# A change to a kernel

A Trainium2 kernel in raw Bass. Each change is traced through the code before it is run; then its result is given, and at the end why.

## The inputs

From the reference program:

~~~python
D_MODEL = 1024
BATCH = 1
SEQ = 2048
DEPTH = 2
N_META = 16
BLOCK = 128
ROPE_THETA = 10000.0
NORM_EPS = 1e-6
NEG_INF = -1e30
A_HEADS = 16
A_KV_HEADS = 2
A_HEAD_DIM = D_MODEL // A_HEADS
A_GROUP = A_HEADS // A_KV_HEADS
A_WINDOW = 128
A_Q_W = A_HEADS * A_HEAD_DIM
A_KV_W = A_KV_HEADS * A_HEAD_DIM
A_QKV = A_Q_W + 2 * A_KV_W
B_HEADS = 16
B_NOPE = 64
B_ROPE = 32
B_V = 64
B_Q_RANK = D_MODEL // 4
B_KV_RANK = D_MODEL // 8
B_IN = B_Q_RANK + B_KV_RANK + B_ROPE
N_GROUPS = 4
EXPERTS_PER_GROUP = 8
N_EXPERTS = N_GROUPS * EXPERTS_PER_GROUP
TOP_K = 2
D_EXPERT = D_MODEL // 4
MOE_BLOCK = 128
N_A_LAYERS = (DEPTH + 1) // 2
N_B_LAYERS = DEPTH // 2
kernel_name = "hybrid_swa_sink_mla_hier_moe_meta"
_drawn_inputs = setup_inputs
def setup_inputs(seed: int = 0) -> dict:
    key = jax.random.key(seed)
    ks = iter(jax.random.split(key, 32))
    f32 = jnp.float32
    def nrm(shape):
        return jax.random.normal(next(ks), shape, f32)
    def dense(shape, fan_in):
        return nrm(shape) * (fan_in ** -0.5)
    def gain(shape):
        return 1.0 + 0.02 * nrm(shape)
    return {
        "x": nrm((BATCH, SEQ, D_MODEL)),
        "meta_tokens": nrm((N_META, D_MODEL)),
        "attn_norm": gain((DEPTH, D_MODEL)),
        "ffn_norm": gain((DEPTH, D_MODEL)),
        "final_norm": gain((D_MODEL,)),
        "a_w_qkv": dense((N_A_LAYERS, D_MODEL, A_QKV), D_MODEL),
        "a_b_qkv": 0.02 * nrm((N_A_LAYERS, A_QKV)),
        "a_sinks": 0.5 * nrm((N_A_LAYERS, A_HEADS)),
        "a_w_o": dense((N_A_LAYERS, A_Q_W, D_MODEL), A_Q_W),
        "a_b_o": 0.02 * nrm((N_A_LAYERS, D_MODEL)),
        "b_w_in": dense((N_B_LAYERS, D_MODEL, B_IN), D_MODEL),
        "b_q_norm": gain((N_B_LAYERS, B_Q_RANK)),
        "b_kv_norm": gain((N_B_LAYERS, B_KV_RANK)),
        "b_w_uq": dense((N_B_LAYERS, B_Q_RANK, B_HEADS * (B_NOPE + B_ROPE)), B_Q_RANK),
        "b_w_ukv": dense((N_B_LAYERS, B_KV_RANK, B_HEADS * (B_NOPE + B_V)), B_KV_RANK),
        "b_w_o": dense((N_B_LAYERS, B_HEADS * B_V, D_MODEL), B_HEADS * B_V),
        "moe_w_group": dense((DEPTH, D_MODEL, N_GROUPS), D_MODEL),
        "moe_b_group": 0.01 * nrm((DEPTH, N_GROUPS)),
        "moe_w_router": dense((DEPTH, D_MODEL, N_EXPERTS), D_MODEL),
        "moe_b_router": 0.01 * nrm((DEPTH, N_EXPERTS)),
        "moe_w_gate": dense((DEPTH, N_EXPERTS, D_MODEL, D_EXPERT), D_MODEL),
        "moe_w_up": dense((DEPTH, N_EXPERTS, D_MODEL, D_EXPERT), D_MODEL),
        "moe_w_down": dense((DEPTH, N_EXPERTS, D_EXPERT, D_MODEL), D_EXPERT),
    }
def setup_inputs(seed=0):
    import zlib
    import numpy as np
    out = dict(_drawn_inputs(seed))
    spreads = {}
    factors = {'final_norm': 2.877,
     'a_sinks': 6.854,
     'b_q_norm': 5.696,
     'b_kv_norm': 6.176,
     'moe_b_group': 3.599}
    for name, (base, spread) in spreads.items():
        noise = np.random.default_rng([zlib.crc32(name.encode()), seed]).standard_normal(out[name].shape)
        drawn = base * np.exp(spread * noise) if base else spread * noise
        out[name] = __import__('jax').numpy.asarray(drawn.astype(out[name].dtype))
    for name, factor in factors.items():
        out[name] = (out[name] * factor).astype(out[name].dtype)
    return out
~~~

## The kernel

This version passes the check below. Parts that the changes do not touch are left out, as marked.

~~~python
import math
from contextlib import ExitStack
import concourse.bass as bass
import numpy as np
from concourse import mybir
F32 = mybir.dt.float32
F32R = mybir.dt.float32r
BF16 = mybir.dt.bfloat16
I32 = mybir.dt.int32
U32 = mybir.dt.uint32
ALU = mybir.AluOpType
ACT = mybir.ActivationFunctionType
AX = mybir.AxisListType
P = 128
D = 1024
DC = D // P
# ... lines 17 to 32 left out
GROUPS, PER, EXPERTS = 4, 8, 32
FE = D // 4
FC = FE // P
CAP = 160
# ... lines 37 to 41 left out
BEYOND = 2 * KEYS // P
assert CAP > P and BEYOND == EXPERTS
class At:
    def __init__(self, turn, c, unroll=2):
        self.turn, self.c, self.unroll = turn, c, unroll
    def back(self, k):
        return At(self.turn, self.c - k, self.unroll)
# ... lines 49 to 51 left out
    def live(self, total=NT):
        return self.turn is not None or 0 <= self.c < total
    def after(self, k):
        return self.turn is not None or self.c >= k
# ... lines 56 to 59 left out
    def uses(self):
        return self.c // 2 if self.turn is None else self.turn * (self.unroll // 2) + self.c // 2
# ... lines 62 to 65 left out
    def uses4(self):
        return self.c // 4 if self.turn is None else self.turn + self.c // 4
    def count(self, per, more):
        return self.n * per + more
def over_steps(eng, first, last, loop_from, loop_to, body, unroll=2):
    for c in range(first, loop_from):
        body(At(None, c))
    if loop_to > loop_from:
        with eng.Fori(0, (loop_to - loop_from) // unroll) as turn:
            for k in range(unroll):
                body(At(turn, loop_from + k, unroll))
    for c in range(max(loop_to, loop_from), last):
        body(At(None, c))
class Space:
# ... lines 80 to 85 left out
    def sb(self, name, shape, dt=F32):
        return self.ctx.enter_context(self.nc.sbuf_tensor(f"{self.tag}_{name}", shape, dt))
    def ps(self, name, shape, dt=F32):
        return self.ctx.enter_context(self.nc.psum_tensor(f"{self.tag}_{name}", shape, dt))
    def sem(self, name):
        self.taken.append(self.nc.alloc_semaphore(f"{self.tag}_{name}"))
        return self.taken[-1]
    def sems(self, name, k):
        return [self.sem(f"{name}{i}") for i in range(k)]
def rows(t, i):
    if i.turn is None:
        return t[i.c * P:(i.c + 1) * P, :]
    return t[0:t.shape[0] // P * P, :].rearrange("(t p) d -> t p d", p=P)[bass.ds(i.n, 1), :, :].rearrange("a p d -> (a p) d")
def tile_at(i):
    return slice(i.c, i.c + 1) if i.turn is None else bass.ds(i.n, 1)
def bcast(vec, n):
    return vec.rearrange("(a n) -> a n", a=1).to_broadcast([P, n])
def attention_a(nc, io, dram):
    with ExitStack() as ctx:
# ... lines 105 to 112 left out
        ident = s.sb("ident", [P, P])
# ... lines 114 to 116 left out
        half = s.sb("half", [P, 1])
# ... lines 118 to 146 left out
        PRJ = s.ps("PRJ", [P, 512])
        S = s.ps("S", [P, 2, 2, 512])
        PT = s.ps("PT", [P, 2, 512])
        O = s.ps("O", [P, 512])
        consts, early = s.sem("consts"), s.sem("early")
        zeroed = s.sem("zeroed")
# ... lines 153 to 168 left out
        scored = s.sem("scored")
# ... lines 170 to 182 left out
        def live(n):
            return 0 <= n < NT
# ... lines 185 to 188 left out
        with nc.Block() as block:
            @block.sync
            def _(sp):
                sp.dma_start(ident[:, :], io["ident"]).then_inc(early, 16)
                sp.dma_start(gcol[:, :], io["gain_a"]).then_inc(early, 16)
                def load_x(n):
# ... lines 195 to 197 left out
                    if n == 0:
                        sp.wait_ge(zeroed, 1)
# ... lines 200 to 236 left out
            def _(pool):
                nc.gpsimd.memset(x[:, 0, :], 0.0)
                nc.gpsimd.memset(vmeta[:, :, :], 0.0)
                nc.gpsimd.memset(half[:, :], -0.5)
                for part in (k_hi, k_lo):
                    nc.gpsimd.memset(part[:, 0, 0:META + P].bitcast(F32), 0.0)
                pool.drain().then_inc(zeroed, 1)
                pool.wait_ge(consts, 16 * NCONST)
                def norm(n):
# ... lines 246 to 249 left out
                    nc.gpsimd.tensor_scalar(rstd[:, n % 2:n % 2 + 1], ssq[:, n % 2:n % 2 + 1], 1.0 / D, EPS, ALU.mult, ALU.add)
                    pool.drain()
                    nc.gpsimd.tensor_tensor(rstd[:, n % 2:n % 2 + 1], rstd[:, n % 2:n % 2 + 1], half[:, :], ALU.pow).then_inc(rstd_ready, 1)
# ... lines 253 to 275 left out
                for n in range(NT):
# ... lines 277 to 287 left out
                    nc.gpsimd.tensor_tensor(qr[:, 0:QW].rearrange("p (h g d) -> p g h d", g=2, d=HD),
                                            qk[:, n % 2, 0:QW].rearrange("p (g h d) -> p g h d", g=2, d=HD),
                                            rot[:, 0:QW].rearrange("p (g h d) -> p g h d", g=2, d=HD), ALU.add).then_inc(roped, 1)
# ... lines 291 to 294 left out
                    nc.gpsimd.tensor_tensor(qr[:, QW:], qk[:, n % 2, QW:], rot[:, QW:], ALU.add)
# ... lines 296 to 299 left out
            def _(act):
                def high(n, b):
# ... lines 302 to 304 left out
                    nc.scalar.copy(x_hi[:, 4 * b:4 * b + 4, :].rearrange("p c t -> p (c t)"), PRJ[:, :]).then_inc(x_high, 1)
                def square(n):
                    act.wait_ge(x_in[n % 2], 16 * (n // 2 + 1))
                    if n == 0:
                        act.wait_ge(zeroed, 1)
# ... lines 310 to 313 left out
                def raise_q(n, b):
                    act.wait_ge(flipped_qk, 3 * n + 1 + b)
                    if n >= 2:
                        act.wait_ge(scored, PAIRS * (n - 1))
                    nc.scalar.copy(q_hi[:, n % 2, 4 * b:4 * b + 4, :].rearrange("p c t -> p (c t)"), PRJ[:, :]).then_inc(qk_high, 1)
                def raise_k(n):
                    act.wait_ge(flipped_qk, 3 * n + 3)
                    if n == 0:
                        act.wait_ge(zeroed, 1)
                        for r in range(4):
                            nc.scalar.copy(k_hi[:, r, 0:META], PRJ[:, 0:META])
                    if n >= 3:
                        act.wait_ge(scored, PAIRS * (n - 2))
                    nc.scalar.copy(k_hi[:, (n + 1) % 4, META:META + P], PRJ[:, 0:P])
                    nc.scalar.copy(k_hi[:, n % 4, META + P:BAND], PRJ[:, 0:P]).then_inc(qk_high, 1)
# ... lines 329 to 336 left out
                act.wait_ge(early, 32)
# ... lines 338 to 347 left out
                for q in range(NP + 6):
# ... lines 349 to 367 left out
                    if 0 <= u < NP:
                        H, i = divmod(u, 4)
                        if i % 2:
# ... lines 371 to 373 left out
                            nc.scalar.copy(pT[:, u % 3, :], PT[:, 1, :]).then_inc(copied_act, 1)
# ... lines 375 to 377 left out
            def _(dve):
# ... lines 379 to 382 left out
                def add(n, g):
# ... lines 384 to 388 left out
                    last = nc.vector.scalar_tensor_tensor(out=qk[:, n % 2, to], in0=PRJ[:, 0:to.stop - to.start], scalar=r,
                                                          in1=bqkv[:, to], op0=ALU.mult, op1=ALU.add)
                    if g == 2:
                        last = nc.vector.scalar_tensor_tensor(out=v[:, n, :], in0=PRJ[:, KVW:2 * KVW], scalar=r,
                                                              in1=bqkv[:, QW + KVW:QKV], op0=ALU.mult, op1=ALU.add)
# ... lines 394 to 406 left out
                def job(p, k):
# ... lines 408 to 415 left out
                    if k in (2, 4, 7):
                        add(p + 2, {2: 0, 4: 1, 7: 2}[k])
                def denominators(H):
# ... lines 419 to 422 left out
                    nc.vector.tensor_tensor(den[:, H % 2, :], psum_row[:, H % 2, :], sexp[:, H % 2, :], ALU.add).then_inc(totalled, 1)
# ... lines 424 to 431 left out
                dve.wait_ge(early, 32)
# ... lines 433 to 447 left out
                for q in range(NP + 8):
# ... lines 449 to 451 left out
                    if q < NP:
                        H, i = divmod(q, 4)
                        dve.wait_ge(scored, q + 1)
                        if q >= 2:
                            dve.wait_ge(exped, q - 1)
                        for g in range(2):
                            j = 2 * i + g
                            last = nc.vector.tensor_tensor_reduce(out=z[:, q % 2, g, :], in0=S[:, q % 2, g, 0:BAND], in1=mask[:, min(n, 2), :],
                                                                  scale=-A_SCALE, scalar=negsinks[:, 2 * k + g:2 * k + g + 1], op0=ALU.add, op1=ALU.min,
                                                                  accum_out=negmax[:, H % 2, j:j + 1])
                        last.then_inc(masked, 1)
                        if i == 3:
                            dve.drain()
                            nc.vector.tensor_tensor(sarg[:, H % 2, :], psinks[:, 8 * (H % 2):8 * (H % 2) + 8], negmax[:, H % 2, :], ALU.add).then_inc(sink_in, 1)
# ... lines 466 to 482 left out
            def _(pe):
                pe.wait_ge(early, 32)
                def flip_x(n, b):
# ... lines 486 to 489 left out
                    if b == 0:
                        pe.wait_ge(x_in[n % 2], 16 * (n // 2 + 1))
                        if n == 0:
                            pe.wait_ge(zeroed, 1)
                    for c in range(4):
                        last = nc.tensor.transpose(PRJ[:, P * c:P * c + P], x[:, n % 2, 512 * b + P * c:512 * b + P * c + P], ident[:, :])
                    last.then_inc(flipped_x, 1)
                def project(n, g):
                    if g == 0:
                        pe.wait_ge(x_split, 2 * n + 2)
                    elif n >= 1:
# ... lines 501 to 511 left out
                def flip_q(n, b):
# ... lines 513 to 517 left out
                    for c in range(4):
                        last = nc.tensor.transpose(PRJ[:, P * c:P * c + P], qr[:, 512 * b + P * c:512 * b + P * c + P], ident[:, :])
                    last.then_inc(flipped_qk, 1)
                def flip_k(n):
                    pe.wait_ge(roped, 2 * n + 2)
                    pe.wait_ge(qk_low, 3 * n + 2)
                    nc.tensor.transpose(PRJ[:, 0:P], qr[:, QW:], ident[:, :]).then_inc(flipped_qk, 1)
# ... lines 525 to 536 left out
                for q in range(NP + 7):
                    n, k = divmod(q, PAIRS)
                    if q < NP:
                        if k == 0:
                            pe.wait_ge(qk_low, 3 * n + 3)
                            if n == 0:
                                pe.wait_ge(zeroed, 1)
# ... lines 544 to 549 left out
                        last.then_inc(scored, 1)
                    job(n, k)
                    u = q - 6
                    if 0 <= u < NP:
# ... lines 554 to 559 left out
                        for a in range(4):
                            g, b = divmod(a, 2)
                            last = nc.tensor.transpose(PT[:, i % 2, P * a:P * a + P], prob[:, H % 3, i, g, META + P * b:META + P * b + P], ident[:, :])
                        last.then_inc(flipped, 1)
                        if i == 3:
                            pe.wait_ge(scaled, 3 * H + 3)
                            pe.wait_ge(copied_dve, 3 * H + 2)
                            nc.tensor.transpose(PT[:, 0, 0:P], pmeta[:, H % 2, :], ident[:, :]).then_inc(flipped, 1)
                    u = q - 7
                    if 0 <= u < NP:
# ... lines 570 to 577 left out
                        for b in range(2):
                            tile = max(m - 1 + b, 0)
                            for g in range(2):
                                last = nc.tensor.matmul(O[HD * g:HD * g + HD, P * i:P * i + P], v[:, tile, HD * g:HD * g + HD],
                                                        pT[:, u % 3, P * (2 * g + b):P * (2 * g + b) + P],
                                                        start=(i == 0 and b == 0), stop=False, skip_group_check=True)
                        last.then_inc(summed, 1)
                        if i == 3:
# ... lines 586 to 588 left out
                            for a in range(4):
                                last = nc.tensor.matmul(O[:, P * a:P * a + P], vmeta[:, a, :], pmT[:, H % 2, :],
                                                        start=False, stop=True, skip_group_check=True)
                            last.then_inc(summed, 1)
def project_and_route(nc, io, dram, keep, layer):
    with ExitStack() as ctx:
        s = Space(nc, ctx, f"pr{layer}")
        first = layer == 0
        NL = GROUPS + EXPERTS
        skip = 0 if first else 1
        T = NT - skip
# ... lines 600 to 604 left out
        wr = s.sb("wr", [P, DC, NL])
        br = s.sb("br", [P, NL])
        bo = s.sb("bo", [P, D])
        gain = s.sb("gain", [P, D])
        ident = s.sb("ident", [P, P])
        half = s.sb("half", [P, 1])
# ... lines 611 to 617 left out
        info = s.sb("info", [P, NT, 7])
        h = s.sb("h", [P, 2, D])
        hsq = s.sb("hsq", [P, D])
        ssq = s.sb("ssq", [P, 2])
        rstd = s.sb("rstd", [P, 2])
# ... lines 623 to 628 stand in the diff
        gneg = s.sb("gneg", [P, 1])
        gexp = s.sb("gexp", [P, GROUPS])
        gsum = s.sb("gsum", [P, 1])
        gid = s.sb("gid", [P, 2])
# ... lines 633 to 642 left out
        both = s.sb("both", [P, 2, EXPERTS], BF16)
# ... lines 644 to 646 left out
        dest = s.sb("dest", [P, 2])
        desti = s.sb("desti", [P, 2, 2], I32)
        rowi = s.sb("rowi", [P, 2, 2, 2], I32)
        cnt = s.sb("cnt", [P, EXPERTS + 1])
        PR = s.ps("PR", [P, 2, 512])
        TX = s.ps("TX", [P, 2, 512])
        LG = s.ps("LG", [P, 512])
        RK = s.ps("RK", [P, 512])
        consts = s.sem("consts")
        early = s.sem("early")
        NEARLY = 3 if first else 2
        w_in = s.sems("w_in", 4)
        w_high, w_split = s.sem("w_high"), s.sem("w_split")
        NCLEAR = 4 if first else 1
        zeroed = s.sem("zeroed")
# ... lines 662 to 668 left out
        projected = s.sem("projected")
        h_ready = s.sem("h_ready")
        squared = s.sem("squared")
        rstd_ready = s.sem("rstd_ready")
# ... lines 673 to 678 stand in the diff
        emaxed = s.sem("emaxed")
        eexped = s.sem("eexped")
        chosen = s.sem("chosen")
        weighed = s.sem("weighed")
# ... lines 683 to 687 left out
        with nc.Block() as block:
            @block.sync
            def _(sp):
                def weights(c):
                    if c >= 4:
                        sp.wait_ge(w_split, c - 3)
                    if first:
# ... lines 695 to 699 left out
                def lists():
                    sp.wait_ge(zeroed, 1)
                    sp.dma_start(wr[:, :, :].rearrange("p c n -> p (c n)"), io["router"][layer, :, :]).then_inc(consts, 16)
                    sp.dma_start(br[:, 0:GROUPS], bcast(io["moe_b_group"][layer, :], GROUPS)).then_inc(keep["bias_in"], 16)
                    sp.dma_start(br[:, GROUPS:NL], bcast(io["moe_b_router"][layer, :], EXPERTS)).then_inc(keep["bias_in"], 16)
# ... lines 705 to 709 left out
                    if first:
# ... lines 711 to 713 left out
                def load(i):
# ... lines 715 to 720 left out
                    if not first:
                        sp.dma_start(res[:, i.slot, :], rows(part(dram["h"]), i)).then_inc(res_in[i.slot], 16)
                    elif i.turn is None and i.c == 0:
# ... lines 724 to 729 left out
                def step(i):
                    if i.turn is None and i.c == 0:
                        sp.wait_ge(zeroed, 1)
                        load(i)
                        if first:
                            sp.dma_start(bo[:, :], bcast(io["a_b_o"][0, :], D)).then_inc(early, 16)
                        for c in range(4, DC):
                            weights(c)
                        sp.dma_start(gain[:, :], bcast(io["ffn_norm"][layer, :], D)).then_inc(early, 16)
                        sp.dma_start(ident[:, :], io["ident"]).then_inc(early, 16)
# ... lines 740 to 742 left out
                    if i.turn is None and i.c == 0:
# ... lines 744 to 754 left out
            def _(pool):
                nc.gpsimd.memset(half[:, :], -0.5)
                nc.gpsimd.memset(zero[:, :], 0.0)
                nc.gpsimd.memset(free[:, :, 0], ROWS)
# ... lines 759 to 767 stand in the diff
                def step(i):
                    if i.turn is None and i.c == 0 and first:
                        bias(i)
                    if i.live(T):
                        pool.wait_ge(squared, i.count(1, 1))
                        pool.sem_inc(held, 1)
                        nc.gpsimd.tensor_scalar(rstd[:, i.slot:i.slot + 1], ssq[:, i.slot:i.slot + 1], 1.0 / D, EPS, ALU.mult, ALU.add)
                        pool.drain()
                        nc.gpsimd.tensor_tensor(rstd[:, i.slot:i.slot + 1], rstd[:, i.slot:i.slot + 1], half[:, :], ALU.pow).then_inc(rstd_ready, 1)
                    if i.back(-1).live(T) and first:
                        bias(i.back(-1))
                    j = i.back(2)
                    if j.turn is None and j.c == -1:
                        pool.wait_ge(consts, 16 * 5)
                        nc.gpsimd.tensor_copy(run[:, :], base[:, :])
                        pool.drain().then_inc(zeroed, 1)
# ... lines 784 to 794 left out
            def _(act):
                def split(i):
                    for b in range(2):
# ... lines 798 to 801 left out
                        nc.scalar.copy(o_hi[:, i.slot, 4 * b:4 * b + 4, :].rearrange("p c t -> p (c t)"),
                                       o[:, i.slot, 512 * b:512 * b + 512]).then_inc(o_high, 1)
                split(At(None, 0))
                for c in range(DC):
                    act.wait_ge(w_in[c % 4], 16 * (2 if first else 1) * (c // 4 + 1))
                    nc.scalar.copy(wo_hi[:, c, :], wo[:, c % 4, :]).then_inc(w_high, 1)
                def keep_x(j):
# ... lines 809 to 818 stand in the diff
                        act.drain().then_inc(gexped, 1)
                        act.wait_ge(emaxed, k.count(1, 1))
                        nc.scalar.activation(eexp[:, :], emax[:, 0:2], ACT.Exp, bias=eneg[:, :], accum_out=esum[:, :])
                        act.drain().then_inc(eexped, 1)
                    j = i.back(1)
                    if i.live(T) and j.live(T):
                        keep_x(j)
# ... lines 826 to 831 stand in the diff
                        act.drain().then_inc(squared, 1)
                over_steps(act, 0, 2 + T, 4, loop_to, step)
            @block.vector
            def _(dve):
                def low_part(low, whole, high):
# ... lines 837 to 846 left out
                dve.wait_ge(early, 16 * NEARLY)
                def route(j):
                    if j.turn is None and j.c == 0:
                        dve.wait_ge(consts, 16 * 5)
                        dve.wait_ge(keep["bias_in"], 32 * (layer + 1))
                        dve.wait_ge(zeroed, 2)
                    dve.wait_ge(scored, j.count(1, 1))
                    nc.vector.tensor_tensor(lg[:, 0:GROUPS], LG[:, 0:GROUPS], br[:, 0:GROUPS], ALU.add)
                    nc.vector.tensor_tensor(lg[:, 8:8 + EXPERTS], LG[:, GROUPS:NL], br[:, GROUPS:NL], ALU.add)
# ... lines 856 to 880 left out
                    nc.vector.tensor_scalar(eid[:, :], eid[:, :], gid[:, 1:2], None, ALU.add)
# ... lines 882 to 887 left out
                    nc.vector.tensor_tensor(both[:, j.slot, :], hot[:, j.slot, 0, :], hot[:, j.slot, 1, :], ALU.add).then_inc(chosen, 1)
# ... lines 889 to 896 left out
                def place_tile(j):
# ... lines 898 to 901 left out
                    nc.vector.tensor_tensor(place[:, :], RK[:, 0:EXPERTS], run[:, :], ALU.add)
                    nc.vector.tensor_copy(rowi[:, j.slot, :, :].rearrange("p k a -> p (k a)"), about[:, 3:7])
                    dve.drain()
                    for k in range(2):
                        nc.vector.tensor_tensor_reduce(out=junk[:, :], in0=hot[:, j.slot, k, :], in1=place[:, :], scale=1.0, scalar=0.0,
                                                       op0=ALU.mult, op1=ALU.add, accum_out=dest[:, k:k + 1])
                        dve.drain()
                    nc.vector.tensor_tensor(run[:, :], run[:, :], RK[:, EXPERTS:2 * EXPERTS], ALU.add)
                    nc.vector.tensor_tensor(desti[:, j.slot, :], dest[:, :], about[:, 1:3], ALU.add)
                    dve.drain()
                    dve.drain().then_inc(placed, 1)
                def step(i):
# ... lines 914 to 924 left out
                    if i.live(T):
                        for b in range(2):
                            dve.wait_ge(projected, i.count(2, 1 + b))
                            if b == 0:
                                if first:
# ... lines 930 to 934 left out
                            nc.vector.tensor_tensor(h[:, i.slot, 512 * b:512 * b + 512], PR[:, b, :], res[:, i.slot, 512 * b:512 * b + 512],
                                                    ALU.add).then_inc(h_ready, 1)
# ... lines 937 to 941 left out
                nc.vector.tensor_scalar(junk[:, :], cnt[:, 0:EXPERTS], -float(CAP), 0.0, ALU.add, ALU.max)
                dve.drain()
                nc.vector.reduce_sum(cnt[:, EXPERTS:EXPERTS + 1], junk[:, :], AX.X)
                dve.drain()
                nc.vector.tensor_copy(keep["counts"][:, :], cnt[:, :])
# ... lines 947 to 957 stand in the diff
                    w = slice(512 * b, 512 * b + 512)
                    nc.tensor.matmul(PR[:, b, :], o_hi[:, i.slot, c, :], wo_hi[:, c, w], start=(c == 0), stop=False)
                    nc.tensor.matmul(PR[:, b, :], o_hi[:, i.slot, c, :], wo_lo[:, c, w], start=False, stop=False)
                    return nc.tensor.matmul(PR[:, b, :], o_lo[:, i.slot, c, :], wo_hi[:, c, w], start=False, stop=(c == DC - 1))
                pe.wait_ge(o_split, 2)
                for c in range(DC):
                    pe.wait_ge(w_split, c + 1)
                    for b in range(2):
                        last = products(At(None, 0), b, c)
# ... lines 967 to 981 stand in the diff
                    j = i.back(1)
                    if j.live(T):
                        pe.wait_ge(xn_ready, j.count(1, 1))
                        for b in range(2):
                            if j.after(1):
                                pe.wait_ge(copied_x, j.back(1).count(2, 1 + b))
                            for c in range(4 * b, 4 * b + 4):
# ... lines 989 to 997 stand in the diff
                        if k.after(1):
                            pe.wait_ge(placed, k.count(1, 0))
                        nc.tensor.matmul(RK[:, 0:EXPERTS], tri[:, 0:P], both[:, k.slot, :], start=True, stop=True)
                        nc.tensor.matmul(RK[:, EXPERTS:2 * EXPERTS], tri[:, P:2 * P], both[:, k.slot, :], start=True, stop=True).then_inc(ranked, 1)
                    if i.live(T) and j.live(T):
                        logit(j)
                over_steps(pe, 1, 2 + T, 4, loop_to, step)
def experts(nc, io, dram, keep, layer):
    with ExitStack() as ctx:
# ... lines 1007 to 1010 left out
        ident = s.sb("ident", [P, P])
# ... lines 1012 to 1019 left out
        first = s.sb("first", [1, BEYOND])
# ... lines 1021 to 1029 left out
        xT = s.sb("xT", [P, 2, DC, CAP])
# ... lines 1031 to 1035 left out
        T = s.ps("T", [P, 2, 512])
        G = s.ps("G", [P, 2, 512])
        U = s.ps("U", [P, 2, 512])
        Y = s.ps("Y", [P, 2, 512])
        early, consts = s.sem("early"), s.sem("consts")
# ... lines 1041 to 1061 left out
        def pick(t, e):
            return t[e.c] if e.turn is None else t[bass.ds(e.n, 1)].rearrange("a p n -> (a p) n")
        def pick3(t, e):
            return t[e.c] if e.turn is None else t[bass.ds(e.n, 1)].rearrange("a p c n -> (a p) c n")
        with nc.Block() as block:
            @block.sync
            def _(sp):
                def slots_of(e):
                    if e.after(4):
                        sp.wait_ge(listed, e.back(4).count(1, 1))
                    sp.dma_start(slot[:, e.slot4, 0, :], pick(slots[:, 0:P, :], e)).then_inc(slot_in[e.slot4], 16)
                    rest = pick(slots[:, P:CAP, :], e).unsqueeze(0).to_broadcast([QN, REST, 2])
                    sp.dma_start(slot[:, e.slot4, 1, :], rest).then_inc(slot_in[e.slot4], 16)
                def step(e):
                    if e.c == 0 and e.turn is None:
                        slots_of(e)
                        sp.dma_start(quarter[:, :], io["quarter"]).then_inc(early, 16)
                        sp.dma_start(ident[:, :], io["ident"]).then_inc(consts, 16)
# ... lines 1080 to 1090 left out
                    if layer == 1 and (e.c in (2, 3, 4, 5) if e.turn is None else e.c == 6):
                        t = (e.c + 4) if e.turn is None else e.turn
                        at = slice(t, t + 1) if e.turn is None else bass.ds(t, 1)
# ... lines 1094 to 1134 left out
            def _(act):
                def step(e):
                    if e.live(EXPERTS):
                        act.wait_ge(flipped, e.count(3, 1))
                        nc.scalar.copy(xT[:, e.slot, 0:4, 0:P], T[:, e.c % 2, :].rearrange("p (c t) -> p c t", t=P)).then_inc(x_act, 1)
                        act.wait_ge(flipped, e.count(3, 3))
                        nc.scalar.copy(xT[:, e.slot, :, P:CAP].rearrange("p (j k) t -> p k j t", k=DC // QN),
                                       T[:, e.c % 2, 0:P * DC // QN].rearrange("p (k j t) -> p k j t", j=QN, t=REST)).then_inc(x_act, 1)
                    f, g = e.back(1), e.back(2)
                    if g.live(EXPERTS):
# ... lines 1145 to 1147 left out
                        nc.scalar.copy(wd_hi[:, :, :].rearrange("p c f -> p (c f)"), wd[:, g.slot4, :, :].rearrange("p c f -> p (c f)")).then_inc(d_high, 1)
# ... lines 1149 to 1153 left out
                    if g.live(EXPERTS):
# ... lines 1155 to 1157 left out
                        nc.scalar.copy(y[:, g.slot, 0:512], Y[:, g.c % 2, :]).then_inc(y_act, 1)
                        act.wait_ge(downed, g.count(3, 3))
                        nc.scalar.copy(yr[:, g.slot, :], Y[:, g.c % 2, 0:QD4]).then_inc(y_act, 1)
                over_steps(act, 0, 2 + EXPERTS, 4, EXPERTS, step, unroll=4)
            @block.vector
            def _(dve):
                def low_part(low, whole, high):
                    return nc.vector.tensor_tensor(low, whole, high.bitcast(F32), ALU.subtract)
                dve.wait_ge(early, 16)
                def find_sources(e):
# ... lines 1168 to 1171 left out
                    nc.vector.tensor_scalar(grow[:, e.slot4, 1:2], slot[:, e.slot4, 1, 0:1], float(QN), quarter[:, :], ALU.mult, ALU.add)
                    nc.vector.tensor_copy(grow[:, e.slot4, 0:1], slot[:, e.slot4, 0, 0:1])
                    dve.drain().then_inc(sources, 1)
                def find_places(e):
                    if e.after(4):
                        dve.wait_ge(y_out[e.slot], (e.uses - 1) * 32)
                    nc.vector.tensor_scalar(prow[:, e.slot4, 1:2], slot[:, e.slot4, 1, 1:2], float(QN), quarter[:, :], ALU.mult, ALU.add)
# ... lines 1179 to 1184 left out
                def list_beyond(k):
                    counts, listed = keep["counts"][0:1, 0:EXPERTS], keep["extra"]
                    if k == 1:
                        dve.wait_ge(consts, 32)
                        nc.vector.tensor_scalar(limit[:, :], index[:, 0:OVER], float(P), float(CAP), ALU.mult, ALU.add)
# ... lines 1190 to 1209 left out
                    if k == 10:
                        nc.vector.tensor_tensor(ahead[:, :], index[:, 0:BEYOND], ahead[:, :], ALU.subtract)
                        nc.vector.tensor_copy(listed[0:1, 1:1 + BEYOND], whose[:, :])
                        nc.vector.tensor_scalar(first[:, :], whose[:, :], float(STRIDE), float(CAP), ALU.mult, ALU.add)
                        dve.drain()
                        nc.vector.scalar_tensor_tensor(out=listed[0:1, 1 + BEYOND:1 + 2 * BEYOND], in0=ahead[:, :], scalar=float(P), in1=first[:, :],
                                                       op0=ALU.mult, op1=ALU.add)
                    dve.drain()
                def step(e):
                    if e.c == 0 and e.turn is None:
# ... lines 1220 to 1224 left out
                    if e.live(EXPERTS):
                        dve.wait_ge(flipped, e.count(3, 2))
                        nc.vector.tensor_copy(xT[:, e.slot, 4:8, 0:P], T[:, (1 + e.c) % 2, :].rearrange("p (c t) -> p c t", t=P)).then_inc(x_dve, 1)
# ... lines 1228 to 1234 left out
                    if e.turn is None and 1 <= e.c <= 10:
# ... lines 1236 to 1253 left out
            def _(pe):
                pe.wait_ge(consts, 32)
                def step(e):
                    if e.live(EXPERTS):
                        pe.wait_ge(x_in[e.slot4], (e.uses4 + 1) * 16)
                        for b in range(2):
# ... lines 1260 to 1263 left out
                            for c in range(4 * b, 4 * b + 4):
                                last = nc.tensor.transpose(T[:, (b + e.c) % 2, P * (c % 4):P * (c % 4) + P], x[:, e.slot4, P * c:P * c + P], ident[:, :])
# ... lines 1266 to 1268 left out
                        for k in range(DC // QN):
                            last = nc.tensor.transpose(T[:, e.c % 2, P * k:P * k + P], xr[:, e.slot4, P * k:P * k + P], ident[:, :])
                        last.then_inc(flipped, 1)
                    f = e.back(1)
                    if f.live(EXPERTS):
# ... lines 1274 to 1278 left out
                        for w, out in ((wg, G), (wu, U)):
                            for k in range(FC):
                                for c in range(DC):
                                    last = nc.tensor.matmul(out[:, f.slot, CAP * k:CAP * k + CAP], w[:, f.slot4, c, P * k:P * k + P], xT[:, f.slot, c, :],
# ... lines 1283 to 1306 left out
def combine_and_project_b(nc, io, dram, keep):
    with ExitStack() as ctx:
# ... lines 1309 to 1319 left out
        ident = s.sb("ident", [P, P])
        half = s.sb("half", [P, 2])
# ... lines 1322 to 1343 left out
        B = s.ps("B", [P, 8, 512])
# ... lines 1345 to 1373 left out
        def columns(i):
            if i.turn is None:
                return slice(0, META) if i.c == 0 else slice(META + (i.c - 1) * P, META + i.c * P)
            return bass.ds(i.n * P - (P - META), P)
        with nc.Block() as block:
            @block.sync
            def _(sp):
# ... lines 1381 to 1392 left out
                sp.dma_start(ident[:, :], io["ident"]).then_inc(ident_in, 16)
# ... lines 1394 to 1402 left out
                def step(i):
# ... lines 1404 to 1407 left out
                    if j.live():
                        sp.wait_ge(k_act, j.count(1, 1))
                        sp.wait_ge(k_dve, j.count(1, 1))
                        n = META if (j.turn is None and j.c == 0) else P
# ... lines 1412 to 1437 left out
            def _(pool):
                nc.gpsimd.memset(half[:, :], -0.5)
                pool.drain()
                def rope(x, rot, out, i, n):
# ... lines 1442 to 1450 left out
                    nc.gpsimd.tensor_tensor(out, out, rot, ALU.add)
                def step(i):
# ... lines 1453 to 1460 left out
                    if h_next.live():
# ... lines 1462 to 1464 left out
                        nc.gpsimd.tensor_scalar(r, ssq[:, h_next.slot:h_next.slot + 1], 1.0 / D, EPS, ALU.mult, ALU.add)
                        pool.drain()
                        nc.gpsimd.tensor_tensor(r, r, half[:, 0:1], ALU.pow).then_inc(rstd_ready, 1)
                    if i.live():
                        pool.wait_ge(csquared, i.count(1, 1))
                        pool.sem_inc(held, 1)
                        for a, n in ((0, QR), (1, KVR)):
                            nc.gpsimd.tensor_scalar(crstd[:, i.slot, a:a + 1], cssq[:, i.slot, a:a + 1], 1.0 / n, EPS, ALU.mult, ALU.add)
                        pool.drain()
                        nc.gpsimd.tensor_tensor(crstd[:, i.slot, :], crstd[:, i.slot, :], half[:, :], ALU.pow).then_inc(crstd_ready, 1)
# ... lines 1475 to 1482 left out
            def _(act):
                def raise_win():
                    for w in range(2):
                        act.wait_ge(win_in[w], 16)
                        nc.scalar.copy(win_hi[:, 4 * w:4 * w + 4, :].rearrange("p c n -> p (c n)"),
                                       win[:, 4 * w:4 * w + 4, :].rearrange("p c n -> p (c n)")).then_inc(win_high, 1)
                def raise_ups():
                    act.wait_ge(ups_in, 48)
                    nc.scalar.copy(wuv_hi[:, :], wuv[:, :]).then_inc(ups_high, 1)
                    for cc in range(2):
                        nc.scalar.copy(wuq_hi[:, cc, :], wuq[:, cc, :]).then_inc(ups_high, 1)
                def step(i):
                    j = i.back(1)
                    if j.live():
                        act.wait_ge(cT_ready, j.count(1, 1))
                        nc.scalar.copy(cT_hi[:, :, :].rearrange("p c t -> p (c t)"), B[:, 3, 0:3 * P]).then_inc(c_high, 1)
                    if i.live():
                        for b in range(2):
                            act.wait_ge(flipped, i.count(2, 1 + b))
                            nc.scalar.copy(xT_hi[:, 4 * b:4 * b + 4, :].rearrange("p c t -> p (c t)"), B[:, b, :]).then_inc(x_high, 1)
                        if i.turn is None and i.c == 0:
                            raise_win()
                    if j.live():
# ... lines 1506 to 1508 left out
                        nc.scalar.copy(kT[:, j.slot, 0:4, :].rearrange("p c t -> p (c t)"), B[:, 4, :]).then_inc(k_act, 1)
# ... lines 1510 to 1512 left out
                        nc.scalar.copy(v[:, j.slot, 0:512], B[:, 6, :]).then_inc(v_act, 1)
# ... lines 1514 to 1518 left out
                    if i.turn is None and i.c == 0:
                        raise_ups()
                    if i.live():
# ... lines 1522 to 1525 left out
                        nc.scalar.copy(c[:, i.slot, :], B[:, 2, 0:B_IN]).then_inc(c_ready, 1)
# ... lines 1527 to 1531 left out
                    if k.live():
                        for a in (0, 2):
# ... lines 1534 to 1536 left out
                            nc.scalar.copy(qT[:, k.slot, 4 * a:4 * a + 4, :].rearrange("p c t -> p (c t)"), B[0:QD, 4 + a, :]).then_inc(qT_act, 1)
                    if j.live():
                        for a in (0, 2):
                            act.wait_ge(qp, j.count(3, a + 1))
                            nc.scalar.copy(q[:, j.slot, 512 * a:512 * a + 512], B[:, a, :]).then_inc(q_act, 1)
                over_steps(act, -1, 2 + NT, 4, NT - 1, step, unroll=4)
            @block.vector
            def _(dve):
                dve.wait_ge(gain_in, 16)
                def normalise(i):
                    dve.wait_ge(h_in[i.slot], (i.uses + 1) * 16)
                    dve.wait_ge(y_in[i.slot], (i.uses + 1) * 16)
                    for k in range(2):
                        w = keep["weights"][:, :, k][:, tile_at(i)]
                        nc.vector.scalar_tensor_tensor(out=h[:, i.slot, :], in0=y[:, i.slot, k, :], scalar=w, in1=h[:, i.slot, :],
                                                       op0=ALU.mult, op1=ALU.add)
# ... lines 1553 to 1626 left out
            def _(pe):
# ... lines 1628 to 1632 left out
                def step(i):
# ... lines 1634 to 1689 left out
                    if i.live():
# ... lines 1691 to 1696 left out
                        nc.tensor.transpose(B[0:ROPE, 3, 3 * P:4 * P], kpe[:, i.slot, :], ident[:, :]).then_inc(cflipped, 1)
                over_steps(pe, 0, 2 + NT, 4, NT - 1, step, unroll=4)
def attention_b(nc, io, dram):
# ... lines 1700 to 1740 left out
    with ExitStack() as ctx:
        s = Space(nc, ctx, "ab")
        ident = s.sb("ident", [P, P])
# ... lines 1744 to 1756 left out
        S = s.ps("S", [P, 2, 512])
# ... lines 1758 to 1768 left out
        scored = s.sem("scored")
# ... lines 1770 to 1792 left out
        with nc.Block() as block:
            @block.sync
            def _(sp):
                def load(p):
                    b = p % 2
                    if p >= 2:
                        sp.wait_ge(scored, 2 * PU * (p - 1))
# ... lines 1800 to 1818 left out
                sp.dma_start(ident[:, :], io["ident"]).then_inc(consts, 16)
# ... lines 1820 to 1838 left out
            def _(pool):
# ... lines 1840 to 1851 left out
                def add(U):
# ... lines 1853 to 1861 left out
                    else:
                        nc.gpsimd.tensor_tensor(to, to, pT[0:r, U % RING, :, 0:n], ALU.add).then_inc(added, 1)
# ... lines 1864 to 1875 left out
            def _(act):
                def raise_(p, i):
# ... lines 1878 to 1882 left out
                    nc.scalar.copy(hi, lo.bitcast(F32)).then_inc(high, 1)
                for i in range(8):
                    raise_(0, i)
                for U in range(NU):
# ... lines 1887 to 1891 left out
                    for h in range(2):
                        act.wait_ge(scored, 2 * U + h + 1)
# ... lines 1894 to 1940 left out
            def _(pe):
                pe.wait_ge(consts, 16 * 4)
                pe.wait_ge(cleared, 1)
                def score(U):
# ... lines 1945 to 1953 left out
                    for h in range(2):
# ... lines 1955 to 1962 left out
                        last.then_inc(scored, 1)
# ... lines 1964 to 2035 left out
def expert_block(nc, io, dram, layer, e, start):
    with ExitStack() as ctx:
        s = Space(nc, ctx, f"eb{layer}")
        ident = s.sb("ident", [P, P])
# ... lines 2040 to 2044 left out
        xT = s.sb("xT", [P, DC, P])
# ... lines 2046 to 2048 left out
        T = s.ps("T", [P, 2, 512])
# ... lines 2050 to 2057 left out
        with nc.Block() as block:
            @block.sync
            def _(sp):
                sp.dma_start(slot[:, :], dram["slot"][bass.ds(start, P), :]).then_inc(slot_in, 16)
                sp.dma_start(ident[:, :], io["ident"]).then_inc(ident_in, 16)
# ... lines 2063 to 2076 left out
            def _(act):
                for b in range(2):
                    act.wait_ge(flipped, b + 1)
                    nc.scalar.copy(xT[:, 4 * b:4 * b + 4, :].rearrange("p c t -> p (c t)"), T[:, b, :]).then_inc(copied, 1)
# ... lines 2081 to 2083 left out
                nc.scalar.copy(y[:, 0:512], Y[:, 0, :]).then_inc(y_ready, 1)
# ... lines 2085 to 2114 left out
def finish(nc, io, dram, keep, out):
    with ExitStack() as ctx:
        s = Space(nc, ctx, "fi")
        gain = s.sb("gain", [P, D])
        half = s.sb("half", [P, 1])
# ... lines 2120 to 2138 left out
        with nc.Block() as block:
# ... lines 2140 to 2157 left out
            def _(pool):
                nc.gpsimd.memset(half[:, :], -0.5)
                pool.drain()
                for t in range(NB):
# ... lines 2162 to 2165 left out
                    nc.gpsimd.tensor_tensor(r, r, half[:, :], ALU.pow).then_inc(rstd_ready, 1)
# ... lines 2167 to 2280 left out
~~~

## The check

Each version is built for the chip and then run in the instruction-level simulator with its race detector on. The run must end, and the outputs must be finite and agree with the reference within bounds. A version can fail by a data race, a semaphore race, a deadlock, NaN or inf, wrong values, a read of memory that it has not written, or a refusal by the build. The simulator fills memory that was never written with NaN and refuses most reads of bytes that still belong to an earlier tile. The race detector takes semaphore waits and drains, with what follows from them, as order. Queue order serves between TensorE's matmuls and transposes, except in the row-tile case below; on another engine it does not order a compute instruction's write after an earlier compute instruction's read, whatever the distance. It also counts as data races, when nothing orders them, two engines on one PSUM bank and 32-partition quadrant, reads included; two matmuls from different row tiles of one tiling mode into one bank and quadrant; and two Pool instructions in which different Q7 cores both read or both write the same 16 partitions, the cores being counted from each operand's start partition. A wait on an engine's compute instruction covers its earlier compute instructions. Most reads of SBUF or PSUM bytes last written under another tensor's name are refused, padding included.

## Change 1, to the kernel above

~~~diff
--- before.py
+++ after.py
@@ -623,6 +623,8 @@
         xn = s.sb("xn", [P, 2, D])
         o_hi, o_lo = s.sb("o_hi", [P, 2, DC, P], F32R), s.sb("o_lo", [P, 2, DC, P], F32R)
         xT = s.sb("xT", [P, DC, P])
+        pick = s.sb("pick", [P, NL])
+        lgT = s.sb("lgT", [P, P])
         lg = s.sb("lg", [P, 8 + EXPERTS])
         gmax = s.sb("gmax", [P, 8])
         gidx = s.sb("gidx", [P, 8], U32)
@@ -673,6 +675,9 @@
         xn_ready = s.sem("xn_ready")
         flipped_x = s.sem("flipped_x")
         copied_x = s.sem("copied_x")
+        halved = s.sem("halved")
+        gathered = s.sem("gathered")
+        picked_ready = s.sem("picked_ready")
         scored = s.sem("scored")
         logits = s.sem("logits")
         gexped = s.sem("gexped")
@@ -759,9 +764,10 @@
                 nc.gpsimd.memset(free[:, :, 1], 2 * ROWS)
                 nc.gpsimd.memset(res[:, 0, :], 0.0)
                 nc.gpsimd.memset(lg[:, :], -3e38)
+                nc.gpsimd.memset(lgT[:, :], 0.0)
                 pool.drain().then_inc(zeroed, 1)
-                if first:
-                    pool.wait_ge(early, 16 * NEARLY)
+                pool.wait_ge(early, 16 * NEARLY)
+                nc.gpsimd.tensor_tensor(pick[:, :], ident[:, 0:NL], ident[:, P // 2:P // 2 + NL], ALU.add).then_inc(picked_ready, 1)
                 def bias(i):
                     pool.wait_ge(res_in[i.slot], (i.uses + 1) * 16)
                     nc.gpsimd.tensor_tensor(res[:, i.slot, :], res[:, i.slot, :], bo[:, :], ALU.add).then_inc(biased, 1)
@@ -809,10 +815,20 @@
                     for b in range(2):
                         act.wait_ge(flipped_x, j.count(2, 1 + b))
                         nc.scalar.copy(xT[:, 4 * b:4 * b + 4, :].rearrange("p c t -> p (c t)"), TX[:, b, :]).then_inc(copied_x, 1)
+                def keep_logits(j):
+                    act.wait_ge(halved, j.count(1, 1))
+                    if j.after(1):
+                        act.wait_ge(scored, j.count(1, 0))
+                    elif j.turn is None:
+                        act.wait_ge(zeroed, 1)
+                    for a in (0, P // 2):
+                        last = nc.scalar.copy(lgT[a:a + NL, :], LG[a:a + NL, P:2 * P])
+                    last.then_inc(gathered, 1)
                 def step(i):
                     k = i.back(2)
                     if i.turn is None and i.c >= T and i.back(1).live(T):
                         keep_x(i.back(1))
+                        keep_logits(i.back(1))
                     if k.live(T):
                         act.wait_ge(logits, k.count(1, 1))
                         nc.scalar.activation(gexp[:, :], lg[:, 0:GROUPS], ACT.Exp, bias=gneg[:, :], accum_out=gsum[:, :])
@@ -826,6 +842,8 @@
                     n = i.back(-1)
                     if n.live(T):
                         split(n)
+                    if i.live(T) and j.live(T):
+                        keep_logits(j)
                     if i.live(T):
                         act.wait_ge(h_ready, i.count(2, 2))
                         nc.scalar.activation(hsq[:, :], h[:, i.slot, :], ACT.Square, accum_out=ssq[:, i.slot:i.slot + 1])
@@ -947,11 +965,13 @@
                 dve.drain()
             @block.tensor
             def _(pe):
-                def half(i, b):
+                def half(i, b, between=None):
                     pe.wait_ge(o_split, i.count(2, 2))
                     if i.after(1):
                         pe.wait_ge(h_ready, i.back(1).count(2, 1 + b))
                     for c in range(DC):
+                        if c == DC // 2 and between is not None:
+                            logit_halves(between)
                         last = products(i, b, c)
                     last.then_inc(projected, 1)
                 def products(i, b, c):
@@ -967,15 +987,24 @@
                         if c == DC - 1:
                             last.then_inc(projected, 1)
                 pe.wait_ge(early, 16 * NEARLY)
-                def logit(j):
+                def logit_halves(j):
                     if j.turn is None and j.c == 0:
                         pe.wait_ge(consts, 16 * 5)
                     pe.wait_ge(copied_x, j.count(2, 2))
                     if j.after(1):
+                        pe.wait_ge(gathered, j.count(1, 0))
+                    for c in range(DC):
+                        a = P // 2 * (c % 2)
+                        last = nc.tensor.matmul(LG[a:a + NL, P:2 * P], wr[:, c, :], xT[:, c, :], start=(c < 2), stop=(c >= DC - 2),
+                                                skip_group_check=True)
+                    last.then_inc(halved, 1)
+                def logit(j):
+                    if j.turn is None and j.c == 0:
+                        pe.wait_ge(picked_ready, 1)
+                    pe.wait_ge(gathered, j.count(1, 1))
+                    if j.after(1):
                         pe.wait_ge(emaxed, j.count(1, 0))
-                    for c in range(DC):
-                        last = nc.tensor.matmul(LG[:, 0:NL], xT[:, c, :], wr[:, c, :], start=(c == 0), stop=(c == DC - 1))
-                    last.then_inc(scored, 1)
+                    nc.tensor.matmul(LG[:, 0:NL], lgT[0:P // 2 + NL, :], pick[0:P // 2 + NL, :], start=True, stop=True).then_inc(scored, 1)
                 def step(i):
                     if i.live(T):
                         half(i, 0)
@@ -989,9 +1018,10 @@
                                 last = nc.tensor.transpose(TX[:, b, P * (c % 4):P * (c % 4) + P], xn[:, j.slot, P * c:P * c + P], ident[:, :])
                             last.then_inc(flipped_x, 1)
                     if i.live(T):
-                        half(i, 1)
+                        half(i, 1, j if j.live(T) else None)
                     k = i.back(2)
                     if i.turn is None and i.c >= T and j.live(T):
+                        logit_halves(j)
                         logit(j)
                     if k.live(T):
                         pe.wait_ge(chosen, k.count(1, 1))
~~~

### Trace

1. The hunks in order.
 - SBUF: adds `pick` [128,36] and `lgT` [128,128].
 - Semaphores: adds `halved`, `gathered`, `picked_ready`.
 - Pool: memsets `lgT`, waits on `early` in both layers, and builds `pick` from two `ident` slices.
 - ScalarE: adds `keep_logits`, copying `LG[a:a+36, 128:256]` to `lgT`. It runs after `keep_x(j)`, in the drain branch and after `split(n)` in live steps.
 - TensorE: `half` gains `between`. `logit_halves` writes `LG` columns 128:256, and `logit` becomes one matmul into `LG[:, 0:36]`.
 - TensorE step: halves run inside `half(i, 1, ...)`, or just before `logit(j)` in the drain.

2. Shapes. With `NL` = 36, `wr[:, c, :]` is [128,36] and `xT[:, c, :]` is [128,128]. The output is therefore 36 partitions by 128 columns, at start partition 0 for even c and 64 for odd c. Both operands start at partition 0 with K = 128, so only one row tile is used. ScalarE may read PSUM and writes SBUF at the same start partition. The final matmul takes `lgT[0:100, :]` as [100,128] and `pick[0:100, :]` as [100,36], giving [128,36]. These operands are legal.

3. Is the algebra right? `pick[p, n]` is 1 for p = n and for p = 64+n, else 0. The product gives `lgT[n,t] + lgT[64+n,t]`, the even chunks plus the odd chunks: the full logit. Rows 36..63 meet zero rows of `pick`, and `lgT` holds zeros there from the memset. Only the summation order changes.

4. Do the two accumulation groups disturb each other in bank `LG`? c=0 starts in quadrants 0 and 1, c=1 in quadrants 2 and 3. The Trainium skill (PSUM) states that `first_mm` clears bits over the bank in the quadrants written, and that groups in different quadrants are independent. The final `start=True` clears all four quadrants, but it waits `gathered >= j+1`, when both halves are finished and read. The next halves start afresh.

5. First writes. `pick` is written after `early` reaches 48 or 32, and that count includes `ident`. PE waits `picked_ready >= 1` at j=0. `lgT` is memset before `zeroed`. ScalarE waits `zeroed >= 1` at j=0, and `gathered` carries that order to PE, rows 36..63 included. For later j, `act.wait_ge(scored, j.count(1, 0))` means the matmul that read the previous `lgT` has finished.

6. Live step, i=5, j=4, k=3. PE reaches `logit_halves(4)` and waits `copied_x >= 10` and `gathered >= 4`. Can DVE still be reading `LG[:, 0:36]` for tile 3? ScalarE in step 5 first waits `logits >= 4` and `emaxed >= 4`, then runs `keep_x(4)`. `copied_x = 10` therefore follows DVE's `emaxed` for tile 3, and with it the two `LG` reads of `route(3)`. `keep_logits(4)` also comes after that wait. The live steps are ordered.

7. Does the new wait inside `half(i, 1)` close a cycle? In step 5 PE needs `copied_x` 10, ScalarE needs `emaxed` 4, and DVE's `route(3)` needs `scored` 4, which PE issued at the end of its step 4. A cycle would exist if DVE placed `route(3)` after its `h(5)` additions, since those wait `projected` 12. The call site of `route` is left out. The printed lines show no such placement.

8. Last live step, i=T-1, j=T-2. PE ends with `logit(T-2)`, giving `scored = T-1`. DVE's `route(T-2)` then reads `LG[:, 0:4]` and `LG[:, 4:36]` on all 128 partitions.

9. Drain step, i=T, j=T-1, k=T-2. ScalarE takes the first branch: `keep_x(i.back(1))`, `keep_logits(i.back(1))`, and only then `act.wait_ge(logits, k.count(1, 1))`. `copied_x = 2T` no longer carries `emaxed` of tile T-2; ScalarE's latest `emaxed` wait is for tile T-3.
 PE here flips after `xn_ready >= T`, then calls `logit_halves(T-1)`. Its waits are `copied_x >= 2T` and `gathered >= T-1`. The latter comes from `keep_logits(T-2)`, which preceded `logit(T-2)` and so says nothing about DVE's reads of its result. `pe.wait_ge(emaxed, j.count(1, 0))` now stands in `logit`, after the halves. Before the change it preceded the only writes to `LG`.

10. Can `xn_ready >= T` supply the missing order? It could if DVE finished the `LG` reads of `route(T-2)` before normalising tile T-1. The lines producing `xn` are left out. The printed ScalarE order bears on it: in step T the passing kernel finishes `keep_x(T-1)`, which needs `flipped_x` and so `xn_ready = T`, before it raises `gexped` for tile T-2. The normalisation therefore cannot stand behind any DVE wait for that `gexped`. If `route` contains that wait, as its place before the weights suggests, the normalisation comes before `route(T-2)` and `xn_ready` covers none of its `LG` reads. Only a `route` whose weight part is a separate later call would leave room for the opposite order.

11. What meets in that case? PE writes `LG[0:36, 128:256]` and `LG[64:100, 128:256]`, while DVE reads `LG[:, 0:36]` in the same bank and quadrants. Disjoint columns do not help: the Trainium skill (PSUM) asks for guarding by bank × quadrant, not by address. `keep_logits(T-1)` also reads the bank from ScalarE before any wait on tile T-2's `logits` or `emaxed`, a second pair against the DVE reads.

12. Drain progress. `halved = T` needs only the flips and `keep_x`. `gathered = T` then releases `logit`, whose `emaxed >= T-1` comes from DVE. ScalarE goes on to `gexp`. No cycle shows in the printed lines. `xT` is safe too: `keep_x(j+1)` waits `flipped_x`, issued on PE after the halves of tile j.

13. Ranking. Arithmetic, operands, initialisation and live-step ordering hold. The weak place is the tail: `logit_halves(T-1)` and `keep_logits(T-1)` touch bank `LG` ahead of the `emaxed` wait that guarded it, with only the unseen DVE order of `xn` and `route` able to cover them. The cycle of step 7 ranks lower, resting only on an unseen call site. The likelier forecast is an unordered bank access between PE (or ScalarE) and DVE in step T, reported as a data race.

Verdict before the run: it fails with a data race (chance of passing: 40 in 100).

### Result

The version failed with a data race.

~~~text
PsumBankConflict: PSUM bank conflict (core 0): PE WRITE(pr0_LG) and the earlier DVE READ(pr0_LG) both use PSUM bank 4, partitions 0-31, and nothing orders them: the earlier instruction is DVE instruction #1496 and engine PE is only synchronized with DVE instructions through #1494.
Prior Instruction I-9016 : DVE TensorTensor out=[dt.float32@pr0_lg_set+8:[[40, 128], [1, 32]]] in=[dt.float32@pr0_LG_set+4:[[512, 128], [1, 32]], dt.float32@pr0_br_set+4:[[36, 128], [1, 32]]] op=AluOpType.add 
Current Instruction I-9715 :  PE Matmult wait:S[pr0_gathered]>=16 out=[dt.float32@pr0_LG_set+128:[[512, 36], [1, 128]]] in=[dt.float32@pr0_xT_set:[[1024, 128], [1, 128]], dt.float32@pr0_wr_set:[[288, 128], [1, 36]]] start_tensor_calc=True stop_tensor_calc=False tile_size=(128, 64) tile_position=(0, 0) 
~~~

## Trying a fix

Steps 9 to 11 found it: layer 0's `logit_halves`, waiting `gathered>=16`, writes `LG` columns 128 onward, while DVE #1496 reads columns 4:36; PE is synchronized only through #1494. The halves need `emaxed`, and the drain's `keep_logits` must follow `gexped`.

~~~diff
--- before.py
+++ after.py
@@ -829,5 +829,4 @@
                     if i.turn is None and i.c >= T and i.back(1).live(T):
                         keep_x(i.back(1))
-                        keep_logits(i.back(1))
                     if k.live(T):
                         act.wait_ge(logits, k.count(1, 1))
@@ -843,5 +842,5 @@
                     if n.live(T):
                         split(n)
-                    if i.live(T) and j.live(T):
+                    if j.live(T):
                         keep_logits(j)
                     if i.live(T):
@@ -994,4 +993,5 @@
                     if j.after(1):
                         pe.wait_ge(gathered, j.count(1, 0))
+                        pe.wait_ge(emaxed, j.count(1, 0))
                     for c in range(DC):
                         a = P // 2 * (c % 2)
@@ -1003,6 +1003,4 @@
                         pe.wait_ge(picked_ready, 1)
                     pe.wait_ge(gathered, j.count(1, 1))
-                    if j.after(1):
-                        pe.wait_ge(emaxed, j.count(1, 0))
                     nc.tensor.matmul(LG[:, 0:NL], lgT[0:P // 2 + NL, :], pick[0:P // 2 + NL, :], start=True, stop=True).then_inc(scored, 1)
                 def step(i):
~~~

The halves now follow `emaxed` of the previous tile, hence its `LG` reads; `halved` and `gathered` carry that order to ScalarE and `logit`. Live steps already had it through `copied_x`. In the drain, ScalarE raises `gexped` and `eexped` before waiting on `halved`, so the new wait should close no cycle even if DVE needs `gexped` before `emaxed`. No semaphore or space is added. The main risk is an unseen later fault, perhaps in layer 1. Chance of passing: 87 in 100.

The patched version passed the check.

The run confirms that `emaxed` before the halves removes the conflict; the patched version was not run on a chip. It cures the fault. In the drain the halves lose their overlap with `route` of the previous tile up to `emaxed`. "the drain's `keep_logits` must follow `gexped`" guesses at left-out lines: it holds only if DVE needs `gexped` before `emaxed`. No run tested that move alone.

## Why change 1 failed

The rule is the check's own: two engines on one PSUM bank and 32-partition quadrant need an order between them, whichever columns they touch. In the original kernel `pe.wait_ge(emaxed, j.count(1, 0))` stood before the only matmuls into `LG`, in the drain too.

A chip can be harmed too (not run): the Trainium skill's PSUM page says overlapping TensorE writes and VectorE reads of one bank and quadrant raise `PSUM_COLLISION`, with wrong data for the reader.

The trace in hindsight. The forecast was right. Steps 9 and 11 decided it and hold: the first found the missing order in the drain, the second gave the bank rule. Steps 7 and 10 rested on left-out lines, the `route` call site and the rest of `route`. The message settles step 10: `xn_ready` does not cover the read it names. The patched version keeps the `between` call and ends, so the cycle asked about in step 7 does not exist there. The second pair of step 11, ScalarE's copy from `LG` against DVE's reads, is not named by the message; in the patched version that copy comes after ScalarE's own `emaxed` wait for the previous tile, and `halved` carries the same order.

To carry over. When matmuls are moved ahead of the wait that guarded their PSUM bank, recheck that bank against every other engine's reads and writes, even at disjoint columns, and do so separately for the drain steps, where ScalarE may run its calls in another order.
